# A change to a kernel

A Trainium2 kernel in Tile. Each change is traced through the code before it is run; then its result is given, and at the end why.

## The inputs

From the reference program:

~~~python
D_MODEL = 2048
BATCH = 1
SEQ = 256
DEPTH = 1
HEAD_DIM = 128
N_HEADS = D_MODEL // HEAD_DIM
N_HEADS_SB = N_HEADS // 2
N_HEADS_DIL = N_HEADS - N_HEADS_SB
D_SB = N_HEADS_SB * HEAD_DIM
D_DIL = N_HEADS_DIL * HEAD_DIM
QKV_WIDTH = 3 * (D_SB + D_DIL)
DILATED_BRANCHES = ((128, 1), (512, 4), (2048, 16))
QUERY_BLOCK = 128
D_FF = 5504
CONV_WIDTH = 3
ROPE_THETA = 10000.0
RMS_EPS = 1e-6
kernel_name = 'hybrid_stickbreaking_dilated_convffn_layer'
_drawn_inputs = setup_inputs
def setup_inputs(seed: int = 0) -> dict:
    key = jax.random.key(seed)
    ks = jax.random.split(key, 16)
    f32 = jnp.float32
    def gain(k, n):
        return 1.0 + 0.05 * jax.random.normal(k, (DEPTH, n), f32)
    return {
        'x': jax.random.normal(ks[0], (BATCH, SEQ, D_MODEL), f32),
        'pre_mix_gain': gain(ks[1], D_MODEL),
        'post_mix_gain': gain(ks[2], D_MODEL),
        'pre_ffn_gain': gain(ks[3], D_MODEL),
        'post_ffn_gain': gain(ks[4], D_MODEL),
        'w_in': jax.random.normal(ks[5], (DEPTH, D_MODEL, QKV_WIDTH), f32) * D_MODEL ** -0.5,
        'sb_out_gain': gain(ks[6], D_SB),
        'dil_out_gain': gain(ks[7], D_DIL),
        'w_out': jax.random.normal(ks[8], (DEPTH, D_SB + D_DIL, D_MODEL), f32) * (D_SB + D_DIL) ** -0.5,
        'w_up': jax.random.normal(ks[9], (DEPTH, D_MODEL, 2 * D_FF), f32) * D_MODEL ** -0.5,
        'conv_w': jax.random.normal(ks[10], (DEPTH, CONV_WIDTH, 2 * D_FF), f32) * CONV_WIDTH ** -0.5,
        'conv_b': 0.02 * jax.random.normal(ks[11], (DEPTH, 2 * D_FF), f32),
        'w_down': jax.random.normal(ks[12], (DEPTH, D_FF, D_MODEL), f32) * D_FF ** -0.5,
    }
def setup_inputs(seed=0):
    import zlib
    import numpy as np
    out = dict(_drawn_inputs(seed))
    spreads = {}
    factors = {'conv_b': 3.435}
    for name, (base, spread) in spreads.items():
        noise = np.random.default_rng([zlib.crc32(name.encode()), seed]).standard_normal(out[name].shape)
        drawn = base * np.exp(spread * noise) if base else spread * noise
        out[name] = __import__('jax').numpy.asarray(drawn.astype(out[name].dtype))
    for name, factor in factors.items():
        out[name] = (out[name] * factor).astype(out[name].dtype)
    return out
~~~

## The kernel

This version passes the check below. Parts that the changes do not touch are left out, as marked.

~~~python
from contextlib import ExitStack
import numpy as np
import concourse.bass as bass
import concourse.tile as tile
from concourse import mybir
from concourse._compat import with_exitstack
F32 = mybir.dt.float32
F32R = mybir.dt.float32r
BF16 = mybir.dt.bfloat16
AF = mybir.ActivationFunctionType
ALU = mybir.AluOpType
PSUM = bass.MemoryType.PSUM
P = 128
D = 2048
S = 256
KT = D // P
NH = 16
DFF = 5504
FT = DFF // P
EPS = 1e-6
RAW_BUFS = 5
SCALE = 128.0 ** -0.5
NEG = -1e30
C_TRI, C_LNC, C_COS, C_SIN, C_MSK, C_ID, C_END = 0, 128, 512, 768, 1024, 1280, 1408
P_PRE, P_HEAD, P_FFN, P_CW, P_CB, P_END = 0, 16, 32, 48, 48 + 258, 48 + 258 + 86
OPENING = (((0,), (0, 0)), ((1,), (0, 1)), ((1, 0), (1, 1)), ((2,), (3,), (0, 2)), ((0, 3), (1, 2)), ((1, 3),))
NPAIR = 17
LATE_PAIRS = 2
HELD = 4
SINGLE_BEHIND = (0, 2, 4, 5, 7, 9, 11, 12, 14)
def _tiles_of_ff():
    pairs, singles, k = [], [], 0
    for m in range(NPAIR):
        pairs.append((k, k + 1))
        k += 2
        if m in SINGLE_BEHIND:
            singles.append(k)
            k += 1
    assert k == FT
    return pairs, singles
PAIRS, SINGLES = _tiles_of_ff()
PLACE = {k: (m, odd) for m, pr in enumerate(PAIRS) for odd, k in enumerate(pr)}
T24_MADE = ((4, 9, 13, 14, 15, 16), (2, 5, 8, 11, 14))
T24_KEPT = [(cp, j) for cp in range(2) for j in range(NPAIR) if j not in T24_MADE[cp]]
def _down_plan(cp):
    left = list(SINGLES)
    before, behind = ((2, (13, 14, 15)), (1, (0, 2, 6, 10)))[cp]
    plan = [("one", left.pop(0)) for _ in range(before)]
    for m in range(NPAIR):
        plan.append(("pair", m))
        if m in behind:
            plan.append(("one", left.pop(0)))
    assert len(left) == HELD
    return plan + [("one", k) for k in left]
class Halves:
    def __init__(self, tiles, part=None):
        self.tiles, self.part = tiles, part
    def __getitem__(self, at):
        rows, k, *rest = at
        t = self.tiles[k // (KT // 2)]
        at = (rows, k % (KT // 2)) + (() if self.part is None else (self.part,)) + tuple(rest)
        return t[at]
class Columns:
    def __init__(self):
        self.halves = []
    def __getitem__(self, at):
        rows, t, cs = at
        h = cs.start // 1024
        assert (cs.stop - 1) // 1024 == h
        return self.halves[h][rows, t, cs.start - 1024 * h:cs.stop - 1024 * h]
@with_exitstack
def layer_kernel(ctx: ExitStack, tc: tile.TileContext, a, out: bass.AP):
    nc = tc.nc
    V, A, T, G = nc.vector, nc.scalar, nc.tensor, nc.gpsimd
    cpool = ctx.enter_context(tc.tile_pool(name="cpool", bufs=1))
    wpool = ctx.enter_context(tc.tile_pool(name="wpool", bufs=3))
    small = ctx.enter_context(tc.tile_pool(name="small", bufs=4))
    ps_mm = ctx.enter_context(tc.tile_pool(name="ps_mm", bufs=4, space=PSUM))
    ps_at = ctx.enter_context(tc.tile_pool(name="ps_at", bufs=4, space=PSUM))
    pinned = [False]
    def pin(ins):
        if pinned[0]:
            tc.keep_in_program_order(ins)
        return ins
    HALF = 1024
    LOW_AT = 80
    def load(src, w, piece=HALF):
        raws = []
        for lo in range(0, w, piece):
            n = min(piece, w - lo)
            raw = wpool.tile([P, n], F32, tag="raw", name="raw", bufs=RAW_BUFS, padded_shape=[P, HALF])
            nc.sync.dma_start(raw, src[:, lo:lo + n])
            raws.append(raw)
        return raws
    def split(raws, kind):
        return [low(raw, high(raw, kind), kind) for raw in raws]
    def high(raw, kind=None):
        at = LOW_AT if kind == "up" else 0
        wh = wpool.tile([P, at + raw.shape[1]], F32R, tag="wh", name="wh", bufs=4, padded_shape=[P, HALF + P])[:, at:]
        pin(A.copy(wh, raw))
        return wh
    def low(raw, wh, kind=None):
        at = LOW_AT if kind in ("qk", "up") else 0
        wl = wpool.tile([P, at + raw.shape[1]], F32R, tag="wl", name="wl", bufs=4, padded_shape=[P, HALF + P])[:, at:]
        pin(V.tensor_tensor(wl, raw, wh.bitcast(F32), op=ALU.subtract))
        return wh, wl
    def mm_stationary(ps, parts, h, low_first):
        lows, highs = ([(low, k) for k in range(KT)] for low in (1, 0))
        order = lows + highs if low_first else highs[:-1] + lows[:1] + highs[-1:] + lows[1:]
        for i, (low, k) in enumerate(order):
            w = parts[k // 8][low][:, k % 8 * P:(k % 8 + 1) * P]
            edge = dict(start=(i == 0), stop=(i == 2 * KT - 1), skip_group_check=True)
            if low:
                T.matmul(ps[:, 0, :], w, h[:, k, 0, :], **edge)
            else:
                T.matmul(ps, w, h[:, k, :, :], **edge)
    def mm_folded(ps, parts, h, low_first, between=None, wide=()):
# ... lines 118 to 120 left out
        for i, (low, k, part) in enumerate(order):
            w = parts[k // 8][low][:, k % 8 * P:(k % 8 + 1) * P]
            pinned[0] = between is not None
            pin(T.matmul(ps, w, h[:, k, part, :], start=(i == 0), stop=(i == 3 * KT - 1)))
            if between and i == 41:
                between()
            pinned[0] = False
            if i in wide:
                T.matmul(spare, w, h[:, k, :, :], start=True, stop=True)
    def mm_stationary_late(two, h):
        def mm(c, k, low, part, **kw):
            ps, parts = two[c]
            T.matmul(ps, parts[k // 8][low][:, k % 8 * P:(k % 8 + 1) * P], h[:, k, part, :], skip_group_check=True, **kw)
# ... lines 134 to 139 left out
        for half in range(2):
            for c in range(2):
                for k in range(half * KT // 2, (half + 1) * KT // 2):
                    mm(c, k, 0, 1, start=False, stop=(c == 0 and k == KT - 1))
        for k in range(KT // 2, KT):
            mm(1, k, 1, 0, start=False, stop=(k == KT - 1))
    def mm_moving(ps, parts, hi, lo, k0, first, last, ts=(0, 1)):
        k1 = k0
        for i, (wh, wl) in enumerate(parts):
            n = wh.shape[1] // 512
            for t in ts:
                tc_ = slice(t * P, (t + 1) * P)
                for j in range(n):
                    k = k1 + j
                    ws = wh[:, j * 512:(j + 1) * 512]
                    T.matmul(ps[t], hi[:, k, tc_], ws, start=(first and i == 0 and j == 0), stop=False)
                    T.matmul(ps[t], lo[:, k, tc_], ws, start=False, stop=False)
                for j in range(n):
                    k = k1 + j
                    T.matmul(ps[t], hi[:, k, tc_], wl[:, j * 512:(j + 1) * 512], start=False,
                             stop=(last and i == len(parts) - 1 and j == n - 1))
            k1 += n
    def rstd_of(v, n):
        l = apool.tile([P, n], F32, tag=f"rl{n}", name="rl", bufs=4)
        A.activation(l, v, AF.Ln)
        r0 = apool.tile([P, n], F32, tag=f"r0{n}", name="r0", bufs=4)
        A.activation(r0, l, AF.Exp, scale=-0.5)
        q = apool.tile([P, n], F32, tag=f"rq{n}", name="rq", bufs=4)
        V.tensor_tensor(q, r0, r0, op=ALU.mult)
        V.tensor_tensor(q, q, v, op=ALU.mult)
        V.tensor_scalar(q, q, -0.5, 1.5, op0=ALU.mult, op1=ALU.add)
        r = apool.tile([P, n], F32, tag=f"rr{n}", name="rr", bufs=4)
        V.tensor_tensor(r, r0, q, op=ALU.mult)
        return r
# ... lines 174 to 185 left out
    for j in range(FT):
        for s in range(2):
            chunks.append(("up", j, s, a["w_up"][j, s], 2048))
    raws, parts_of, between = {}, {}, {}
    LOADS, SPLITS = 2, 1
    def ahead(i, splits=SPLITS):
        if i + LOADS >= len(chunks):
            down.load(2 * (i + 1 + LOADS - len(chunks)))
        if i + 1 == len(chunks):
            down.prepare(2)
        while len(raws) < min(len(chunks), i + 1 + LOADS):
            j = len(raws)
            if j in between:
                nc.sync.dma_start(*between[j])
            raws[j] = load(chunks[j][3], chunks[j][4])
        while len(parts_of) < min(len(chunks), i + 1 + splits):
            j = len(parts_of)
            parts_of[j] = split(raws[j], chunks[j][0])
        return parts_of[i]
    A.preload_act_table_set("natural_log_exp_and_others")
    hT2 = Halves([cpool.tile([P, KT // 2, 2, S], F32R, tag=f"hT{i}", name=f"hT{i}") for i in range(2)])
    ident = cpool.tile([P, P], F32, name="ident")
    negones = cpool.tile([P, P], F32, name="negones")
    par = cpool.tile([P, P_END], F32, name="par")
    hT = [Halves(hT2.tiles, i) for i in range(2)]
    phA = tc.tile_pool(name="phA", bufs=2)
    apool = phA.__enter__()
    cst = apool.tile([P, C_END - P], F32, name="cst", bufs=1)
    gpre = small.tile([P, KT], F32, name="gpre", bufs=1, padded_shape=[P, KT + 32])
    x1 = apool.tile([P, 2, D], F32, name="x1", bufs=1)
    x1_kept = nc.dram_tensor("x1_kept", (S, D), F32, kind="Internal").ap()
    mix = [apool.tile([P, NH, S], F32R, name=f"mix{i}", bufs=1) for i in range(2)]
    mg = apool.tile([P, 2, D], F32, name="mg", bufs=1)
    gbc = apool.tile([P, D], F32, name="gbc", bufs=1)
    xt = mg.rearrange("p t d -> p (t d)").rearrange("p (k s) -> p k s", k=KT)
    def load_x(lo, hi, eng=nc.sync):
        eng.dma_start(xt[:, lo:hi, :], a["xT"][:, lo * S:hi * S].rearrange("p (k s) -> p k s", k=hi - lo))
    def split_x(lo, hi):
        for k in range(lo, hi):
            gp = gpre[:, k:k + 1]
            A.activation(hT[0][:, k, :], xt[:, k, :], AF.Copy, scale=gp)
            V.scalar_tensor_tensor(hT[1][:, k, :], xt[:, k, :], gp, hT[0][:, k, :].bitcast(F32), op0=ALU.mult, op1=ALU.subtract)
    nc.scalar.dma_start(gpre, a["par"][:, P_PRE:P_PRE + KT])
    warm = apool.tile([P, 512], BF16, tag="half", name="warm", bufs=1)
    V.memset(warm, 0.0)
    idle = ps_at.tile([P, 512], F32, tag="at", name="idle")
    for _ in range(9):
# ... lines 233 to 236 left out
    def load_opening():
        at = 0
        for names in OPENING:
            n = sum(S if len(name) == 1 else 512 for name in names)
            if n < HALF and len(opening) < 4:
                piece = apool.tile([P, n], F32, tag="opening", name="opening", bufs=2)
            else:
                piece = wpool.tile([P, n], F32, tag="raw", name="raw", bufs=RAW_BUFS, padded_shape=[P, HALF])
# ... lines 245 to 251 left out
    def high_x(k):
        pin(A.activation(hT[0][:, k, :], opening[k,], AF.Copy, scale=gpre[:, k:k + 1]))
    def low_x(k):
        pin(V.scalar_tensor_tensor(hT[1][:, k, :], opening[k,], gpre[:, k:k + 1], hT[0][:, k, :].bitcast(F32),
                                   op0=ALU.mult, op1=ALU.subtract))
    first = [None, None]
    def high_block(g, k):
        if k % 2 == 0:
            first[g] = [wpool.tile([P, HALF], F32R, tag=tag, name=tag, bufs=4, padded_shape=[P, n]) for tag, n in (("wh", HALF + P), ("wl", HALF + P))]
        c = slice(k % 2 * 512, k % 2 * 512 + 512)
        parts_of[g].append(tuple(w[:, c] for w in first[g]))
        pin(A.copy(parts_of[g][k][0], opening[g, k]))
    def low_block(g, k):
        wh, wl = parts_of[g][k]
        pin(V.tensor_tensor(wl, opening[g, k], wh.bitcast(F32), op=ALU.subtract))
# ... lines 267 to 302 left out
    tri = apool.tile([P, P], F32R, name="tri", bufs=1)
    ones = apool.tile([P, P], F32R, name="ones", bufs=1)
    gain = apool.tile([P, NH + 1], F32, name="gain", bufs=1, padded_shape=[P, P])
    eps = gain[:, NH:NH + 1]
    G.memset(eps, EPS)
    rB = apool.tile([P, 2, S], F32, name="rB", bufs=1)
    cosR = apool.tile([P, 2, S], F32, name="cosR", bufs=1)
    sinR = apool.tile([P, 2, S], F32, name="sinR", bufs=1)
    rstd1 = cpool.tile([P, 2], F32, name="rstd1", padded_shape=[P, 2 + 112])
    def along_rows(r, name, dg):
        ps = ps_at.tile([P, S], F32, tag="at", name=name)
        for t in range(2):
            V.tensor_scalar(dg[:, t, :], ident, r[t], -1.0, op0=ALU.mult, op1=ALU.mult)
            T.matmul(ps[:, t * P:(t + 1) * P], negones, dg[:, t, :], start=True, stop=True)
        return ps
    def first_norm():
        V.tensor_copy(tri, cst[:, C_TRI:C_TRI + P])
        V.tensor_scalar(ones, negones, -1.0 / P, None, op0=ALU.mult)
        ss = small.tile([P, 2], F32, tag="ssx", name="ssx", bufs=1)
        for t in range(2):
            A.activation(gbc, x1[:, t, :], AF.Square, accum_out=ss[:, t:t + 1])
        v0 = small.tile([P, 2], F32, tag="vx", name="vx", bufs=1)
        V.tensor_scalar(v0, ss, 1.0 / D, EPS, op0=ALU.mult, op1=ALU.add)
        V.tensor_copy(rstd1, rstd_of(v0, 2))
        dg = apool.tile([P, 2, P], F32, tag="half", name="diag", bufs=1)
# ... lines 328 to 335 left out
    def bank(kind):
        if not banks:
            banks.append({})
            for name in ("score0", "score1", "head0", "head1"):
                banks[0][name] = ps_at.tile([P, 512], F32, tag="at", name=name)
        n = banks[0].get(kind, 0)
        banks[0][kind] = n + 1
        return banks[0][f"{kind}{n % 2}"]
    def halved(src, n, name):
        h, l = (apool.tile([P, n], F32R, tag=name + x, name=name + x, bufs=1) for x in "hl")
        A.copy(h, src)
        V.tensor_tensor(l, src, h.bitcast(F32), op=ALU.subtract)
        return h, l
    def three(out, stationary, moving, stop):
        for i, (a_, b_) in enumerate(((0, 0), (0, 1), (1, 0))):
            T.matmul(out, stationary[a_], moving[b_], start=(i == 0), stop=(stop and i == 2), skip_group_check=True)
    def stick_head(h, qk):
        V.tensor_tensor(qk, qk, rB, op=ALU.mult)
        qs = halved(qk.rearrange("p s c -> p (s c)")[:, 0:3 * P], 3 * P, "q")
        yield
        z = bank("score")[:, 0:3 * P]
        three(z[:, 0:S], [q[:, S:3 * P] for q in qs], [q[:, 0:S] for q in qs], False)
        yield
        T.matmul(z[:, S:3 * P], qk[:, 1, P:S], qk[:, 0, P:S], start=False, stop=True, skip_group_check=True)
        edge = z.rearrange("p (n c) -> p n c", n=3)[:, 0:3:2, :]
        V.tensor_tensor(edge, edge, cst[:, C_MSK:C_MSK + 2 * P].rearrange("p (n c) -> p n c", n=2), op=ALU.add)
        e = apool.tile([P, 3 * P], F32, tag="t15", name="e", bufs=3)
# ... lines 363 to 365 left out
        sp = apool.tile([P, 3 * P], F32, tag="t15", name="sp", bufs=3)
        V.scalar_tensor_tensor(sp, z, 0.0, e, op0=ALU.max, op1=ALU.add)
        sph = apool.tile([P, 3 * P], F32R, tag="t2", name="sph", bufs=3, padded_shape=[P, 512])
        A.copy(sph, sp)
        spl = apool.tile([P, 3 * P], F32R, tag="t2", name="spl", bufs=3, padded_shape=[P, 512])
        V.tensor_tensor(spl, sp, sph.bitcast(F32), op=ALU.subtract)
        yield
        T.matmul(z, tri, sph, start=False, stop=False, skip_group_check=True)
        T.matmul(z, tri, spl, start=False, stop=False, skip_group_check=True)
        yield
        T.matmul(z[:, P:S], negones, sp[:, S:3 * P], start=False, stop=True, skip_group_check=True)
        at = apool.tile([P, 3 * P], F32, tag="atw", name="atw", bufs=3)
        A.activation(at, z, AF.Exp)
        ats = halved(at[:, 0:S], S, "at")
        yield
        v0, v1 = vts[h // 4]
        hc = slice((h % 4) * P, (h % 4 + 1) * P)
        both = bank("head")
        po, mean = both[:, 0:S], both[:, S:2 * S]
        three(po, [v0[:, i, hc] for i in range(2)], ats, False)
        yield
        T.matmul(po[:, P:S], v1[:, hc], at[:, S:3 * P], start=False, stop=True, skip_group_check=True)
        sq = apool.tile([P, S], F32, tag="sq", name="sq", bufs=1)
        A.activation(sq, po, AF.Square)
        sqs = apool.tile([P, 2, S], F32R, tag="on", name="sqs", bufs=1)
        A.copy(sqs[:, 0, :], sq)
        V.tensor_tensor(sqs[:, 1, :], sq, sqs[:, 0, :].bitcast(F32), op=ALU.subtract)
        yield
        for i in range(2):
            T.matmul(mean, ones, sqs[:, i, :], start=(i == 0), stop=(i == 1), skip_group_check=True)
        yield
        r0 = apool.tile([P, S], F32, tag="r0", name="r0", bufs=1)
        A.activation(r0, mean, AF.Ln, bias=eps)
        A.activation(r0, r0, AF.Exp, scale=-0.5)
        q = apool.tile([P, S], F32, tag="sq", name="q", bufs=1)
# ... lines 401 to 408 left out
    def dilated_head(h, qk):
        rot = apool.tile([P, 2, S], F32, tag="t2", name="rot", bufs=3)
# ... lines 411 to 415 left out
        qs = halved(qk.rearrange("p s c -> p (s c)")[:, P:4 * P], 3 * P, "q")
        yield
        yield
        z = bank("score")[:, 0:3 * P]
        T.matmul(z[:, 0:P], qk[:, 0, 0:P], qk[:, 1, 0:P], start=True, stop=True)
        three(z[:, P:3 * P], [q[:, 0:P] for q in qs], [q[:, P:3 * P] for q in qs], True)
        sm = apool.tile([P, 3 * P], F32, tag="t15", name="sm", bufs=3)
        m = apool.tile([P, 2], F32, tag="m", name="m", bufs=4)
        den = apool.tile([P, 2], F32, tag="den", name="den", bufs=4)
# ... lines 425 to 428 left out
        for t, cs in ((0, slice(0, P)), (1, slice(P, 3 * P))):
            A.activation(sm[:, cs], sm[:, cs], AF.Exp, bias=m[:, t:t + 1], accum_out=den[:, t:t + 1])
        yield
        yield
        pt = bank("score")[:, 0:3 * P]
        for i in range(3):
            T.transpose(pt[:, i * P:(i + 1) * P], sm[:, i * P:(i + 1) * P], ident)
        at = apool.tile([P, 3 * P], F32, tag="atw", name="atw", bufs=3)
        A.copy(at, pt)
        yield
        yield
        vt = vts[h // 4]
        hc = slice((h % 4) * P, (h % 4 + 1) * P)
# ... lines 442 to 446 left out
        hs = apool.tile([P, 2], F32, tag="hs", name="hs", bufs=4)
        for t in range(2):
            jk = apool.tile([P, P], BF16, tag="sq", name="jk", bufs=1, padded_shape=[P, 512])
            A.activation(jk, po[:, t, :], AF.Square, accum_out=hs[:, t:t + 1])
        v = apool.tile([P, 2], F32, tag="hv", name="hv", bufs=4)
        e2 = apool.tile([P, 2], F32, tag="e2", name="e2", bufs=4)
# ... lines 453 to 455 left out
        on = apool.tile([P, 2, P], F32, tag="on", name="on", bufs=1, padded_shape=[P, 2, S])
        for t in range(2):
            V.tensor_scalar(on[:, t, :], po[:, t, :], r[:, t:t + 1], None, op0=ALU.mult)
        yield
        yield
        for t in range(2):
            T.transpose(pt[:, t, :], on[:, t, :], ident)
# ... lines 463 to 466 left out
    class Rows:
        def __init__(self, dst, name, blocks=4):
            self.dst = dst
            self.ss = small.tile([P, 2, blocks], F32, tag="ss" + name, name="ss" + name, bufs=1)
        def squares(self, ps, t, c):
            if phB:
                jk = phB.tile([P, 512], BF16, tag="cv0", name="jkd", bufs=1)[:, 0:ps.shape[-1]]
            else:
                jk = apool.tile([P, 512], BF16, tag="jks", name="jks", bufs=1)[:, 0:ps.shape[-1]]
            pin(A.activation(jk, ps, AF.Square, accum_out=self.ss[:, t, c:c + 1]))
        def take(self, ps, t, c):
            cs = slice(c * 512, (c + 1) * 512)
            pin(V.scalar_tensor_tensor(self.dst[:, t, cs], ps, -0.5, gbc[:, cs], op0=ALU.mult, op1=ALU.mult))
        def mean(self, t, n=4):
            v = small.tile([P, 1], F32, tag="rv", name="rv")
            jk = small.tile([P, n], F32, tag="rj", name="rj", padded_shape=[P, 5])
            pin(V.tensor_scalar(jk, self.ss[:, t, 0:n], 1.0 / D, EPS, op0=ALU.mult, op1=ALU.add, accum_out=v))
            r0 = small.tile([P, 1], F32, tag="rr", name="rr")
            pin(A.activation(r0, v, AF.Ln))
            pin(A.activation(r0, r0, AF.Exp, scale=-0.5))
            return v, r0
        def newton(self, v, r0, scale=None):
            q = small.tile([P, 1], F32, tag="rq", name="rq")
            pin(V.scalar_tensor_tensor(q, r0, v, r0, op0=ALU.mult, op1=ALU.mult))
            if scale is not None:
                r1 = small.tile([P, 1], F32, tag="rr", name="rr")
                pin(A.mul(r1, r0, scale))
                r0 = r1
            r = small.tile([P, 1], F32, tag="rs", name="rs")
            pin(V.scalar_tensor_tensor(r, q, 3.0, r0, op0=ALU.subtract, op1=ALU.mult))
            return r
    def second_norm():
        ps = ps_at.tile([P, S], F32, tag="at", name="r2ps")
        for t in range(2):
            pin(T.matmul(ps[:, t * P:(t + 1) * P], negones, pair[:, t, :], start=True, stop=True))
        V.tensor_scalar(r2B, ps, -0.5, None, op0=ALU.mult)
    active = []
    def step():
        for _ in range(2):
            for gen in list(active):
                if next(gen, "end") == "end":
                    active.remove(gen)
# ... lines 509 to 515 left out
    LATE = 2
    gate = [None]
    pair = None
    def convolved(ps, p, s):
# ... lines 520 to 522 left out
        V.tensor_tensor(u, ps, r2B, op=ALU.mult)
        cv = phB.tile([P, S], F32, tag=f"cv{s}", name="cv", bufs=1)
# ... lines 525 to 530 left out
        else:
# ... lines 532 to 537 left out
            m, odd = PLACE[p]
            y = waiting if m == NPAIR - 2 else pair
            V.tensor_tensor(y[:, 2 * odd:2 * odd + 2, :], gate[0], cv, op=ALU.mult)
            if odd == 1 and m < NPAIR - LATE_PAIRS:
                block_sums(y, y[:, 4:7])
                yh, yl = (yp[m][:, i, :, :] for i in range(2))
                A.copy(yh, y)
                V.tensor_tensor(yl, y, yh.bitcast(F32), op=ALU.subtract)
    def block_sums(y, sums):
        a11, a21, a12, a22 = (y[:, j, :] for j in range(4))
        s1, s2, s4 = (sums[:, j, :] for j in range(3))
        V.tensor_tensor(s1, a22, a21, op=ALU.subtract)
        V.tensor_tensor(a21, a11, a21, op=ALU.subtract)
        V.scalar_tensor_tensor(s2, s1, -1.0, a11, op0=ALU.mult, op1=ALU.subtract)
        V.tensor_tensor(s4, a12, s2, op=ALU.add)
    def late_pair(m, y, pieces):
        block_sums(y, pair[:, 4:7, :])
        for src, lo, hi in pieces:
            yh, yl = (yp[m][:, i, lo:hi, :] for i in range(2))
            A.copy(yh, src)
            V.tensor_tensor(yl, src, yh.bitcast(F32), op=ALU.subtract)
    class Down:
        AHEAD = 3
        SHUT = 13
        PAIR = (
            ("Rb", ((1, 0, 0), (3, 6, 512))),
            ("Ra", ((2, 2, 0),)),
            ("T13", ((5, 4, 0), (7, 1, 512))),
            ("T24", ((6, 5, 0), (4, 3, 512))),
        )
        ONE = ((4, 1, 0), (3, 0, 512), (2, 0, 0), (8, 1, 512))
        def __init__(self):
            self.units, self.tiles, self.presums, self.summed = [], [], [], []
            kept = [nc.dram_tensor(f"{n}_kept", (2, NPAIR, 2, P, HALF // 2), F32, kind="Internal").ap() for n in ("t13", "t24")]
            self.sums13, self.sums24, self.ticks = [], [], 0
            for cp in range(2):
                at = 0
                for kind, j in _down_plan(cp):
                    first = len(self.tiles)
                    w = lambda lo, hi: a["w_dn"][cp, :, at + lo:at + hi]
                    if kind == "one":
                        self.tiles.append(w(0, 1024))
                        self.units.append((cp, "one", j, first, self.ONE))
                        at += 1024
                        continue
                    t13, t24 = (k[cp, j] for k in kept)
                    self.tiles += [w(0, 1024), t13, w(1024, 1536)]
                    self.sums13.append((t13, w(0, 1024), a["w_12"][cp, j]))
                    if (cp, j) in T24_KEPT:
                        self.tiles.append(t24)
                        self.sums24.append((t24, w(512, 1536), t13))
                    for what, prods in self.PAIR:
                        self.units.append((cp, what, j, first, prods))
                    at += 1536
            self.raws, self.parts = [], []
            self.slots = {("ring", i): -1 for i in range(RAW_BUFS)}
            self.done = 0
            self.left = {}
            for i, u in enumerate(self.units):
                for bank, _, _ in u[4]:
                    last = bank == 8 and i >= len(self.units) - HELD
                    for key in ((1, 8, 0), (1, 8, 256)) if last else ((u[0], bank),):
                        self.left[key] = self.left.get(key, 0) + 1
            self.begun = set()
        def copy_blocks(self, kept, blocks):
            tc.keep_in_program_order(nc.sync.dma_start(kept.rearrange("o p c -> p o c"), blocks.rearrange("p (o c) -> p o c", o=2)))
        def add_block(self, to, block):
            flat = lambda t: t if t.shape[-1] == 2048 else t.rearrange("(r x) c -> r (x c)", x=4)
            tc.keep_in_program_order(G.dma_start(flat(to), flat(block), accum_op=ALU.add, max_dma_last_dim=8192))
        def presum(self):
            tick = self.ticks
            self.ticks += 1
            n, odd = divmod(tick, 2)
            if n < len(self.sums13):
                t13, blocks, b12 = self.sums13[n]
                if odd:
                    self.add_block(t13[0], b12)
                    self.add_block(t13[1], b12)
                else:
                    self.copy_blocks(t13, blocks)
                return
            tick -= 2 * len(self.sums13)
            for n, (t24, blocks, t13) in enumerate(self.sums24):
                at = tick - 3 * n
                if at == 0:
                    self.copy_blocks(t24, blocks)
                elif at == 1:
                    self.add_block(t24[0], t13[0])
                elif at == 2:
                    self.add_block(t24[1], t24[0])
        def room_for(self, slot):
            kind, i = slot
            if kind == "ring":
                return wpool.tile([P, HALF], F32, tag="raw", name="raw", bufs=RAW_BUFS)
            if kind == "four":
                return four[:, i, :]
            if kind == "pair":
                return phB.tile([P, HALF], F32, tag="pair", name="rawp", bufs=1, padded_shape=[P, 11 * P])
            return phB.tile([P, HALF], F32, tag=f"yp{i}", name="rawy", bufs=1, padded_shape=[P, 14 * P])
        def load(self, n):
# ... lines 638 to 651 left out
                self.raws.append(raw)
        def prepare(self, n):
            while len(self.parts) < min(len(self.units), n):
                cp, what, j, first, _ = self.units[len(self.parts)]
                self.done = first
                self.load(first + len(self.slots))
                assert len(self.raws) >= min(len(self.tiles), first + (1 if what == "one" else 4))
                if what == "one":
                    one = self.raws[first]
                    self.parts.append(low(one, high(one)))
                    continue
                kept = (cp, j) in T24_KEPT
                rb, t13, b21 = self.raws[first:first + 3]
                t24 = self.raws[first + 3] if kept else b21
                src = {"T13": t13, "T24": t24, "Rb": rb, "Ra": b21[:, 512:]}[what]
                self.parts.append(low(src, high(src)))
                if what == "Rb" and not kept:
                    pin(V.tensor_tensor(b21[:, 0:512], t13[:, 0:512], rb[:, 512:], op=ALU.add))
                elif what == "Ra" and not kept:
                    pin(V.tensor_tensor(b21[:, 512:], b21[:, 0:512], b21[:, 512:], op=ALU.add))
        def multiply(self, u, prods=None, lo=0, hi=512):
            cp, what, j, _, every = self.units[u]
            wh, wl = self.parts[u]
            for bank, row, c in every if prods is None else prods:
                if what == "one":
                    n = SINGLES.index(j)
                    yh, yl = (y[:, n, row * P:(row + 1) * P] for y in yt)
                else:
                    yh, yl = (yp[j][:, i, row, :] for i in range(2))
                key = (cp, bank) if hi - lo == 512 else (cp, bank, lo)
                ps = self.ps[key[1:]]
                self.left[key] -= 1
                cs = slice(c + lo, c + hi)
                T.matmul(ps, yh, wh[:, cs], start=key not in self.begun, stop=False, skip_group_check=True)
                T.matmul(ps, yl, wh[:, cs], start=False, stop=False, skip_group_check=True)
                T.matmul(ps, yh, wl[:, cs], start=False, stop=True, skip_group_check=True)
                self.begun.add(key)
        def combine(self, cp):
            if cp:
                us = phB.tile([P, 3 * 512], F32, tag=f"yp{NPAIR - LATE_PAIRS - 1}", name="us", bufs=1, padded_shape=[P, 14 * P])
                u0, u1, u2 = (us[:, i * 512:(i + 1) * 512] for i in range(3))
                u3 = fg[:, 1, 1536:2048]
            else:
                u0, u1, u2, u3 = (fg[:, i % 2, i // 2 * 512:i // 2 * 512 + 512] for i in range(4))
            ps = {b: self.ps[b,] for b in range(1, 9)}
            def add(to, p, u, op=ALU.add):
                tc.keep_in_program_order(V.tensor_tensor(to, p, u, op=op))
            tc.keep_in_program_order(A.copy(u0, ps[1]))
            add(ps[2], ps[2], u0)
            yield
            add(u1, ps[6], u0)
            add(u2, ps[5], u1)
            yield
            add(ps[3], ps[3], u2, ALU.subtract)
            add(u1, ps[7], u1)
            if cp == 0:
                add(u3, ps[5], u1)
                yield
            add(ps[4], ps[4], u1)
            if cp == 1:
                add(u3, ps[5], u1)
            add(u3 if cp else ps[8], ps[8], u3, ALU.subtract)
            yield
        CLOSED = {2: (0, 0), 3: (0, 1), 4: (1, 0), 8: (1, 1)}
        def squares(self, cp, bank, lo=0, hi=512):
            t, c = self.CLOSED[bank]
            rows.squares(self.ps[(bank,) if hi - lo == 512 else (bank, lo)], t, 2 * cp + c + (1 if lo else 0))
        def take(self, cp, bank, lo=0, hi=512, eng=V):
            t, c = self.CLOSED[bank]
            ps = self.ps[(bank,) if hi - lo == 512 else (bank, lo)]
            cs = slice((2 * cp + c) * 512 + lo, (2 * cp + c) * 512 + hi)
            if eng is V:
                pin(V.scalar_tensor_tensor(fg[:, t, cs], ps, -0.5, gbc[:, cs], op0=ALU.mult, op1=ALU.mult))
            else:
                pin(A.mul(fg[:, t, cs], ps, -0.5))
                pin(eng.tensor_tensor(fg[:, t, cs], fg[:, t, cs], gbc[:, cs], op=ALU.mult))
        def run(self):
            n = len(self.units) // 2
            last_pair = max(u for u in range(n) if self.units[u][1] != "one")
            closing = (8, 3, 4, 2)
            for cp in range(2):
                self.ps = {(b,): ps_at.tile([P, 512], F32, tag="at", name=f"p{b}") for b in ((1, 6, 7, 5) if cp else (5, 7, 6, 1))}
                self.ps |= {(b,): ps_mm.tile([P, 512], F32, tag="mm", name=f"p{b}") for b in ((2, 3, 8, 4) if cp else (4, 3, 2, 8))}
                for u in range(cp * n, (cp + 1) * n - (HELD if cp else 0)):
                    if u == 0:
                        self.slots |= {("four", i): -1 for i in range(4)}
                    elif u == 6:
                        late_pair(NPAIR - 1, pair, [(pair, 0, 7)])
                    elif u == 26:
                        late_pair(NPAIR - 2, waiting, [(waiting, 0, 4), (pair[:, 4:7, :], 4, 7)])
                        self.slots["pair", 0] = -1
                    what, j = self.units[u][1:3]
                    if cp == 0 and what == "Rb" and j == self.SHUT:
                        for i in range(4):
                            del self.slots["four", i]
                    elif cp == 0 and what == "Rb" and j == NPAIR - 1:
                        open_columns()
                    elif cp == 1 and what == "Rb" and 1 <= j < NPAIR - LATE_PAIRS:
                        self.slots["yp", j - 1] = -1
                    pinned[0] = True
                    self.prepare(u + 1 + self.AHEAD)
                    pinned[0] = False
                    if u == n - 1:
                        for b in closing:
                            self.multiply(u, [x for x in self.ONE if x[0] == b])
                            self.squares(0, b)
                            self.take(0, b)
                    else:
                        self.multiply(u)
                    since = u - cp * n - last_pair
                    if since == -2:
                        if cp:
                            fg.halves.append(cpool.tile([P, 2, D // 2], F32, tag="hT1", name="fg1", padded_shape=[P, 4, D // 2]))
                        combining = self.combine(cp)
                        next(combining)
                    if since in (0, 1, 2):
                        next(combining)
            u = 2 * n - HELD
            pinned[0] = True
            self.prepare(2 * n)
            next(combining)
            pinned[0] = False
            held = range(u, 2 * n)
            last = fg[:, 1, 1536:2048]
            self.ps |= {(8, lo): ps_at.tile([P, 256], F32, tag="at", name="p9") for lo in (0, 256)}
            x1s = []
            for h in range(4):
                x1s.append(wpool.tile([P, HALF], F32, tag="raw", name="x1b", bufs=RAW_BUFS, padded_shape=[P, HALF]))
                nc.sync.dma_start(x1s[h], x1_kept[h // 2 * P:(h // 2 + 1) * P, h % 2 * HALF:(h % 2 + 1) * HALF])
            x1p = [ps_at.tile([P, 512], F32, tag="at", name="x1p") for _ in range(2)]
            def put(t, lo, hi, r, eng=V, store=nc.sync):
                x = x1s[2 * t + lo // HALF][:, lo % HALF:(hi - 1) % HALF + 1]
                if t == 0 and lo >= HALF:
                    x = x1p[lo // 512 - 2][:, lo % 512:(hi - 1) % 512 + 1]
                if t == 1 and eng is V:
                    x = x1q[lo // 512][:, lo % 512:(hi - 1) % 512 + 1]
                if eng is G:
                    pin(G.tensor_tensor(fg[:, t, lo:hi], fg[:, t, lo:hi], x, op=ALU.add))
                else:
                    pin(V.scalar_tensor_tensor(fg[:, t, lo:hi], fg[:, t, lo:hi], r, x, op0=ALU.mult, op1=ALU.add))
                if store is not None:
                    store.dma_start(out[t * P:(t + 1) * P, hi - 512 if eng is G else lo:hi], fg[:, t, hi - 512 if eng is G else lo:hi])
            def products(bank, lo=0, hi=512, some=held):
                for v in some:
                    self.multiply(v, [x for x in self.ONE if x[0] == bank], lo, hi)
            x1q = {}
            def move(c):
                x1q[c] = ps_mm.tile([P, 512], F32, tag="mm", name="x1q")
                pin(A.copy(x1q[c], x1s[2 + c // 2][:, c % 2 * 512:c % 2 * 512 + 512]))
            def park(i):
                pin(A.copy(x1p[i], x1s[1][:, i * 512:(i + 1) * 512]))
            pinned[0] = True
            products(2, some=held[:-1])
            for lo in (0, 256):
                products(8, lo, lo + 256, held[:1])
            products(2, some=held[-1:])
            self.squares(1, 2)
            self.take(1, 2, eng=G)
            move(1)
            park(0)
            for lo in (0, 256):
                p9 = self.ps[8, lo]
                pin(V.tensor_tensor(p9, p9, last[:, lo:lo + 256], op=ALU.add))
            products(3)
# ... lines 816 to 847 left out
    for i, (kind, p, s, _, w) in enumerate(chunks):
        parts = ahead(i, 0 if (kind, p, s) == ("out", 3, 3) else SPLITS)
        if kind == "v":
            if s == 0:
                pool, tag = (ps_at, "at") if p == 1 else (ps_mm, "mm")
                mm["v", p] = [pool.tile([P, 512], F32, tag=tag, name="mmv") for _ in range(2)]
# ... lines 854 to 860 left out
            else:
                mm_moving(mm["v", p], parts, hT[0], hT[1], 4 * s, s == 0, s == 3)
            if s == 3 and p > 0:
                late = LATE if p == 1 else 0
        if kind in ("v", "qk") and late is not None:
            if late == 0:
# ... lines 867 to 869 left out
                for g in gs:
                    if g < 2:
                        v0 = apool.tile([P, 2, 512], F32R, tag="vt", name="vs")
                        v1 = apool.tile([P, 512], F32, tag="opening", name="v1", bufs=2, padded_shape=[P, 768])
# ... lines 874 to 879 left out
                    vts[g] = apool.tile([P, 2, 512], F32, tag="vt", name="vt")
# ... lines 881 to 887 left out
        elif kind == "qk":
            ps = ps_mm.tile([P, 2, S], F32, tag="mm", name="mmqk")
            mm_stationary(ps, parts, hT2, s)
            if s == 0:
                qk = apool.tile([P, 2, S], F32, tag="qk", name="qk", bufs=2)
            half = apool.tile([P, S], F32, tag="half", name="half", bufs=1)
# ... lines 894 to 898 left out
        elif kind == "out":
            if s == 0:
                mm["out", p] = [ps_mm.tile([P, 512], F32, tag="mm", name="mmo") for _ in range(2)]
                if rows is None:
                    nc.sync.dma_start(gbc, a["gpost"][0:1, :].partition_broadcast(P))
                    rows = Rows(mg, "o")
            if p == 3 and s == 2:
                held = parts
                continue
# ... lines 908 to 913 left out
            else:
# ... lines 915 to 918 left out
                def square(t, *cs):
                    for c in cs:
                        sq.squares(x1[:, t, col(c)], t, c)
                def keep(t):
                    nc.sync.dma_start(x1_kept[t * P:(t + 1) * P, :], x1[:, t, :])
                pts = {}
                col = lambda c: slice(c * 512, (c + 1) * 512)
                def update(t, c, lo=0, hi=512):
                    cs = slice(c * 512 + lo, c * 512 + hi)
                    pin(V.scalar_tensor_tensor(x1[:, t, cs], mg[:, t, cs], r[t], x1[:, t, cs], op0=ALU.mult, op1=ALU.add))
                def turn(t, b):
                    if b not in pts:
                        pool, tag = (ps_mm, "mm") if b in (4, 5) else (ps_at, "at")
                        pts[b] = pool.tile([P, 2, S], F32, tag=tag, name="pth")
                    for j in range(2):
                        k = 2 * b + j
                        pin(T.transpose(pts[b][:, j, t * P:(t + 1) * P], x1[:, t, k * P:(k + 1) * P], ident))
                def highs(b):
                    for j in range(2):
                        k = 2 * b + j
                        gp = par[:, P_FFN + k:P_FFN + k + 1]
                        pin(A.activation(hT[0][:, k, :], pts[b][:, j, :], AF.Copy, scale=gp))
                def lows(b):
                    for j in range(2):
                        k = 2 * b + j
                        gp = par[:, P_FFN + k:P_FFN + k + 1]
                        pin(V.scalar_tensor_tensor(hT[1][:, k, :], pts[b][:, j, :], gp, hT[0][:, k, :].bitcast(F32),
                                                   op0=ALU.mult, op1=ALU.subtract))
                for t in range(2):
# ... lines 948 to 955 left out
                    if t == 0:
                        for c in range(4):
                            update(0, c)
                        hs = [high(raw, "up") for raw in raws[i + 1]]
                        up0.append(low(raws[i + 1][0], hs[0], "up"))
                        hs.append(high(raws[i + 2][0], "up"))
                        square(0, 0)
                square(0, 1)
# ... lines 964 to 970 left out
                for b in range(2, 4):
                    turn(1, b)
                    highs(b)
                hs.append(high(raws[i + 2][1], "up"))
                update(1, 3)
                up0.append(low(raws[i + 1][1], hs[1], "up"))
                parts_of[i + 1] = up0
                for b in range(4, 6):
# ... lines 979 to 988 left out
                square(1, 0, 1)
                hs.append(high(raws[i + 3][0], "up"))
                square(1, 2, 3)
                hs.append(high(raws[i + 3][1], "up"))
                lows(2)
                lows(3)
                parts_of[i + 2] = [low(raws[i + 2][0], hs[2], "up")]
                for b in range(4, 8):
                    lows(b)
                parts_of[i + 2].append(low(raws[i + 2][1], hs[3], "up"))
                vs = [sq.mean(t) for t in range(2)]
                parts_of[i + 3] = [low(raws[i + 3][0], hs[4], "up")]
                rs = [sq.newton(*v) for v in vs]
                parts_of[i + 3].append(low(raws[i + 3][1], hs[5], "up"))
                keep(0)
                keep(1)
                pinned[0] = False
                phA.__exit__(None, None, None)
                phB = ctx.enter_context(tc.tile_pool(name="phB", bufs=2))
                pair_and_late = phB.tile([P, 11, P], F32, tag="pair", name="pair", bufs=1)
                pair, waiting = pair_and_late[:, 0:7, :], pair_and_late[:, 7:11, :]
                yt = [phB.tile([P, len(SINGLES), S], F32R, name=f"yt{i}", bufs=1) for i in range(2)]
                yp = [phB.tile([P, 2, 7, P], F32R, tag=f"yp{m}", name=f"yp{m}", bufs=1) for m in range(NPAIR - LATE_PAIRS)]
        else:
            ps = ps_mm.tile([P, S], F32, tag="mm", name="mmu", padded_shape=[P, 512])
            if p == 0 and s == 0:
                held = [(ps, parts)]
                continue
            if p == 0:
                held.append((ps, parts))
                mm_stationary_late(held, hT2)
                r2B = cpool.tile([P, S], F32, name="r2B")
                for t in range(2):
                    tc.keep_in_program_order(V.tensor_scalar(pair[:, t, :], ident, rs[t], -1.0, op0=ALU.mult, op1=ALU.mult))
                continue
            if p == 1 and s == 0:
                mm_folded(ps, parts, hT2, s, second_norm)
                for c in range(2):
                    convolved(held[c][0], 0, c)
            elif p == 1:
                spare = ps_at.tile([P, 512], F32, tag="at", name="spare")
                mm_folded(ps, parts, hT2, s, wide=(8, 40))
            else:
                mm_folded(ps, parts, hT2, s)
            convolved(ps, p, s)
        if kind == "qk" and s == 0 or kind == "out":
            if kind == "qk":
                ahead(i, 2)
            step()
        if i >= 7:
            down.presum()
    fg = Columns()
    late = cpool.tile([P, LATE_PAIRS, 2, 7, P], F32R, tag="hT1", name="yl", padded_shape=[P, LATE_PAIRS, 2, 8, P])
    yp += [late[:, i, :, :, :] for i in range(LATE_PAIRS)]
    four = cpool.tile([P, 4, HALF], F32, tag="hT0", name="four")
    def open_columns():
        nonlocal gbc
        room = cpool.tile([P, 4, D // 2], F32, tag="hT0", name="room")
        fg.halves.append(room[:, 0:2, :])
        gbc = room[:, 2:4, :].rearrange("p a b -> p (a b)")
        nc.sync.dma_start(gbc, a["gpost"][1:2, :].partition_broadcast(P))
    rows = Rows(fg, "d", 5)
    tc.keep_in_program_order(A.preload_act_table_set("natural_log_exp_and_others"))
    down.run()
def _constants():
    f32 = np.float32
    c = np.zeros((P, C_END), f32)
    i = np.arange(P)
    c[:, C_ID:C_ID + P] = np.eye(P, dtype=f32)
    c[:, C_TRI:C_TRI + P] = np.where(i[:, None] >= i[None, :], f32(-1), f32(0))
    q, k = np.arange(S)[:, None], np.arange(S)[None, :]
    d = q - k
    n = np.zeros((S, S), np.int64)
    for window, dil in ((128, 1), (512, 4), (2048, 16)):
        n += (d >= 0) & (d % dil == 0) & (d // dil <= window // dil)
    ln = np.where(n > 0, np.log(np.maximum(n, 1)), NEG).astype(f32)
    c[:, C_LNC:C_LNC + P] = ln[:P, :P]
    c[:, C_LNC + P:C_LNC + 3 * P] = ln[P:, :]
    inv = f32(10000.0) ** (-np.arange(0, P, 2, dtype=f32) / f32(P))
    ang = np.arange(S, dtype=f32)[None, :] * inv[:, None].astype(f32)
    c[:, C_COS:C_COS + S] = np.concatenate([np.cos(ang), np.cos(ang)], 0)
    c[:, C_SIN:C_SIN + S] = np.concatenate([-np.sin(ang), np.sin(ang)], 0)
    c[:, C_MSK:C_MSK + 2 * P] = np.tile(np.where(i[:, None] >= i[None, :], f32(NEG), f32(0)), 2)
    return c
def _laid_out(inp):
    x = np.asarray(inp["x"])[0]
    w_in = np.asarray(inp["w_in"])[0]
    blk = w_in.reshape(KT, P, 48, P).transpose(2, 1, 0, 3)
    q = np.concatenate([blk[0:8], blk[24:32]], 0)
    k = np.concatenate([blk[8:16], blk[32:40]], 0)
    wv = w_in.reshape(4, 4, P, 12, 512).transpose(3, 0, 2, 1, 4)
    cols = lambda v, n: np.asarray(v).reshape(n, P).T
    heads = np.concatenate([np.asarray(inp["sb_out_gain"])[0], np.asarray(inp["dil_out_gain"])[0]])
    par = np.concatenate([
        cols(inp["pre_mix_gain"], KT), cols(heads, NH), cols(inp["pre_ffn_gain"], KT),
        np.asarray(inp["conv_w"])[0].reshape(3, 2 * FT, P).transpose(2, 1, 0).reshape(P, 6 * FT),
        cols(inp["conv_b"], 2 * FT)], 1)
    dn = np.asarray(inp["w_down"])[0].reshape(FT, P, 4, 512)
    blocks = []
    for cp in range(2):
        for kind, j in _down_plan(cp):
            k0, k1 = PAIRS[j] if kind == "pair" else (j, j)
            order = ((k0, 0), (k1, 1), (k1, 0)) if kind == "pair" else ((j, 0), (j, 1))
            blocks += [dn[k, :, 2 * cp + c] for k, c in order]
    n_dn = 2 * FT - NPAIR
    w_dn = np.stack(blocks).reshape(2, n_dn, P, 512).transpose(0, 2, 1, 3).reshape(2, P, n_dn * 512)
    w_12 = np.stack([dn[k0, :, 2 * cp + 1] for cp in range(2) for k0, _ in PAIRS]).reshape(2, NPAIR, 32, 2048)
    w_v = np.concatenate([wv[4:6], wv[10:12]], 0).reshape(4, 4, P, 2048)
    xT = x.T.reshape(KT, P, S)
# ... lines 1098 to 1114 left out
def kernel(**inputs):
    import concourse.bacc as bacc
    from concourse.bass_utils import run_bass_kernel_spmd
    nc = bacc.Bacc("TRN2", target_bir_lowering=False, num_devices=1, dynamic_dma_scratch_size=256)
    arrays = _laid_out(inputs)
    aps = {n: nc.dram_tensor(f"in_{n}", v.shape, F32, kind="ExternalInput").ap() for n, v in arrays.items()}
    out = nc.dram_tensor("out_0", (S, D), F32, kind="ExternalOutput").ap()
    with tile.TileContext(nc) as tc:
        layer_kernel(tc, aps, out)
    r = run_bass_kernel_spmd(nc, [{f"in_{n}": v for n, v in arrays.items()}], core_ids=[0])
    return np.asarray(r.results[0]["out_0"]).reshape(1, S, D)
~~~

## The check

Each version is built for the chip and then run in the instruction-level simulator with its race detector on. The run must end, and the outputs must be finite and agree with the reference within bounds. A version can fail by a data race, a semaphore race, a deadlock, NaN or inf, wrong values, a read of memory that it has not written, or a refusal by the build. The simulator fills memory that was never written with NaN and refuses most reads of bytes that still belong to an earlier tile. Tile gives a tile its slot at its first write; tiles of one tag take their slots in the order in which the code first writes them, while other ready work may be reordered; a deadlock over slots is found when the kernel is built. The race detector takes semaphore waits and drains, with what follows from them, as order. Queue order serves between TensorE's matmuls and transposes, except in the row-tile case below; on another engine it does not order a compute instruction's write after an earlier compute instruction's read, whatever the distance. It also counts as data races, when nothing orders them, two engines on one PSUM bank and 32-partition quadrant, reads included; two matmuls from different row tiles of one tiling mode into one bank and quadrant; and two Pool instructions in which different Q7 cores both read or both write the same 16 partitions, the cores being counted from each operand's start partition. A wait on an engine's compute instruction covers its earlier compute instructions. Most reads of SBUF or PSUM bytes last written under another tensor's name are refused, padding included.

## Change 1, to the kernel above

~~~diff
--- before.py
+++ after.py
@@ -40,7 +40,7 @@
     return pairs, singles
 PAIRS, SINGLES = _tiles_of_ff()
 PLACE = {k: (m, odd) for m, pr in enumerate(PAIRS) for odd, k in enumerate(pr)}
-T24_MADE = ((4, 9, 13, 14, 15, 16), (2, 5, 8, 11, 14))
+T24_MADE = ((4, 9, 13, 14, 15), (2, 5, 8, 11))
 T24_KEPT = [(cp, j) for cp in range(2) for j in range(NPAIR) if j not in T24_MADE[cp]]
 def _down_plan(cp):
     left = list(SINGLES)
@@ -586,7 +586,7 @@
                     if (cp, j) in T24_KEPT:
                         self.tiles.append(t24)
                         self.sums24.append((t24, w(512, 1536), t13))
-                    for what, prods in self.PAIR:
+                    for what, prods in self.PAIR[2:] + self.PAIR[:2] if j == NPAIR - 1 else self.PAIR:
                         self.units.append((cp, what, j, first, prods))
                     at += 1536
             self.raws, self.parts = [], []
@@ -697,11 +697,14 @@
             def add(to, p, u, op=ALU.add):
                 tc.keep_in_program_order(V.tensor_tensor(to, p, u, op=op))
             tc.keep_in_program_order(A.copy(u0, ps[1]))
+            add(u1, ps[6], u0)
+            yield
             add(ps[2], ps[2], u0)
-            yield
-            add(u1, ps[6], u0)
+            if cp == 1:
+                yield
             add(u2, ps[5], u1)
-            yield
+            if cp == 0:
+                yield
             add(ps[3], ps[3], u2, ALU.subtract)
             add(u1, ps[7], u1)
             if cp == 0:
@@ -759,12 +762,12 @@
                     else:
                         self.multiply(u)
                     since = u - cp * n - last_pair
-                    if since == -2:
+                    if since == -1:
                         if cp:
                             fg.halves.append(cpool.tile([P, 2, D // 2], F32, tag="hT1", name="fg1", padded_shape=[P, 4, D // 2]))
                         combining = self.combine(cp)
                         next(combining)
-                    if since in (0, 1, 2):
+                    if since in ((0,) if cp else (0, 1, 2)):
                         next(combining)
             u = 2 * n - HELD
             pinned[0] = True
~~~

### Trace

1. The diff, in order.
 - `T24_MADE` loses pair 16 of cp 0 and pair 14 of cp 1, so `T24_KEPT`, `sums24` and the DRAM tensor `t24_kept` gain two users.
 - For `j == NPAIR - 1` the units become T13, T24, Rb, Ra.
 - `combine` moves `add(u1, ps[6], u0)` before the first yield and regroups the others (PSUM banks 1 to 8, scratch u0 to u3).
 - `run` starts `combine` at `since == -1`; the later steps are `(0,)` for cp 1 and `(0, 1, 2)` for cp 0.

2. Unit order for pair 16. In `_down_plan` the last pair is followed by four singles, so `last_pair` is now the Ra unit of pair 16. T13 sits at since -3, T24 at -2, Rb at -1, Ra at 0. T13 closes banks 5 and 7, T24 closes bank 6 and adds to 4, Rb closes bank 1 and adds to 3, Ra adds to 2. `ONE` touches only 4, 3, 2 and 8. At since -1 banks 1, 6, 5 and 7 are complete, which is what `A.copy(u0, ps[1])` and `add(u1, ps[6], u0)` need.

3. Are the generator steps counted right? For cp 0 the yields come after u1, after u2, after u3, and at the end: four. The `next` calls are at since -1, 0, 1, 2: four. For cp 1 the yields are after u1, after `ps[2]`, and at the end: three; the calls are at -1, 0 and after `prepare(2 * n)`. No StopIteration arises.

4. Does `add(ps[2], ps[2], u0)` race with Ra? It is traced after the Ra `multiply` at since 0, and later singles accumulate into bank 2 with `start=False`. The Trainium skill's PSUM page says a VectorE write leaves the `has_written` bits alone, so they add onto the sum. Each add has two tensor inputs, never two from PSUM: u0 to u3 are SBUF slices. The arithmetic is unchanged: u1 = p6+u0, u2 = p5+u1, u1 += p7, and so on, each in the same dependency order. Tile supplies the waits between engines.

5. Scratch slots. For cp 1 `us` takes tag `yp14`, whose previous tile is last read by pair 14's units; those precede pair 16. The half `fg1` takes tag `hT1` behind `late`, which Ra of pair 16 still reads at since 0. Its first write in the printed lines is u3 in the last `next`, after Ra, so the slot can be released by then. For cp 0 `open_columns` runs at Rb of pair 16, now the third unit, before `combine` writes `fg` at since -1. `fg.halves` is therefore filled in time.

6. `prepare` with the new order: pair 16 is kept in both passes, so T24 reads `self.raws[first + 3]` and needs no in-place addition by Rb or Ra. The assertion asks for `first + 4` raws, and T13, the first unit, can use them; the slot count is at least the ring's five. Pair 14 of cp 1 keeps the old order, and it too reads a kept tile. The body of `load` is left out.

7. Who writes the two new kept sums? Only `presum`, a step at a time: `at == 0` copies the blocks, 1 and 2 add. Its need is 2 ticks for each of 34 `sums13` entries, 68, plus 3 for each `sums24` entry. Before, `T24_KEPT` had 34 - 11 = 23 entries: 69, in all 137. After, 34 - 9 = 25: 75, in all 143.

8. How many ticks are given? The call is `if i >= 7: down.presum()` at the end of each pass of the chunk loop. Most of the chunk list is left out, but its size follows from printed lines. `w_v` is `(4, 4, P, 2048)`, giving 16 "v" chunks; 16 heads with s of 0 and 1 give 32 "qk"; p and s of 0 to 3 give 16 "out" (`("out", 3, 3)` is the last); `FT` times 2 gives 86 "up". That makes 150, i from 0 to 149, and 143 passes have i >= 7.

9. Three of those passes leave by `continue` before the call: out with `p == 3 and s == 2`, and up (0,0) and (0,1). So at most 140 ticks occur. The passing version needs 137, which agrees with this count. No printed line after the loop calls `presum`: it goes `fg = Columns()`, tiles, `rows`, the table preload, `down.run()`. The printed lines of `run` and `ahead` have no call either; some lines of `run` at the very end are left out, but those come after all tiles are prepared by `prepare(2 * n)`.

10. Which sums are missed? Ticks 0 to 139 less 68 leave relative ticks 0 to 71, which finish entries 0 to 23. Entry 24 needs 72, 73 and 74 and gets none: not the copy, nor either add. Entries are appended in plan order, so entry 24 is the last kept pair, (1, 16). It is kept, since `T24_MADE[1]` is `(2, 5, 8, 11)`.

11. Is it read? `self.tiles.append(t24)` puts `t24_kept[1, 16]` into the tile list, and `prepare` takes `t24 = self.raws[first + 3]` for it, split by `low(src, high(src))` and multiplied into banks 6 and 4. The tensor is `kind="Internal"`, with no other writer. The load thus reads DRAM bytes never written, which the simulator holds as NaN.

12. Weighing. The combine reordering, yields and slots close. The remaining fault is a count on which no schedule has any bearing: 143 ticks needed, 140 given, so the sum of pair 16 in the second pass is loaded without ever being made. The forecast is a read of memory never written; should that read not be caught as such, the NaN would spread through banks 6 and 4 into the output.

Verdict before the run: it reads memory that it has not written, or goes out of bounds (chance of passing: 5 in 100).

### Result

The version produced NaN or inf.

~~~text
NonfiniteError: t24_kept has 131072 nan elements, 100%
~~~

## Trying a fix

Steps 7 to 11 found it: 143 ticks needed, 140 given. The 131072 NaN elements of `t24_kept` are one entry, 2 x 128 x 512, matching the unmade pair (1, 16). The missing ticks must precede the load of that entry; running them before `down.run()` keeps both new kept pairs.

~~~diff
--- before.py
+++ after.py
@@ -1041,4 +1041,6 @@
         if i >= 7:
             down.presum()
+    while down.ticks < 2 * len(down.sums13) + 3 * len(down.sums24):
+        down.presum()
     fg = Columns()
     late = cpool.tile([P, LATE_PAIRS, 2, 7, P], F32R, tag="hT1", name="yl", padded_shape=[P, LATE_PAIRS, 2, 8, P])
~~~

The loop issues ticks 140, 141 and 142: the copy and both adds of the last entry, before the code traces its load, so Tile can order them. They touch only DRAM and need no tile slot. The risks are kept order on the sync and Pool queues, and a fault in the regrouped `combine` or in the left-out `load` that the NaN hid. The generator steps and bank closings count out, so a pass is likely. Chance of passing: 87 in 100.

The patched version passed the check.

The pass confirms that the missing ticks were the fault. It does not prove the figure 140, which rests partly on left-out lines of the loop, since the `while` issues however many are missing; nor was the patched version run on a chip. The patch cures the fault and keeps the whole change. It gives up issuing the last ticks among the chunk passes, which starting at `i >= 4` might have kept.

## Why change 1 failed

An Internal DRAM tensor holds only what the kernel writes, so every `t24_kept` entry in the tile list needs its copy and both adds before the load. The rule comes from the code. By the trace's count, three ticks were to spare before the change. A chip would load whatever those HBM bytes hold and multiply it into banks 6 and 4, so its output should be wrong too (inferred, not run).

The trace in hindsight. Steps 7 to 11 decided it, and the trace reached the real cause.

The chunk total in step 8 and the tick count in step 9 rest partly on left-out lines: most of the chunk list, and possible further calls or `continue`s in the loop. The message names the tensor and a size that fits one whole entry, but not the pair; that it is (1, 16) follows from the order in which `presum` makes the sums. The repair bears out that ticks were missing. Its pass also settles in the simulator the doubts on the unit order, the generator steps and the scratch slots in steps 2 to 6.

To carry over. When a change adds entries to work that is handed out a step per pass of another loop, count the steps needed against the calls really made, including passes that leave by `continue` before the call.
